# A change to a kernel

A Trainium2 kernel in raw Bass. Each change is traced through the code before it is run; then its result is given, and at the end why.

## The inputs

From the reference program:

~~~python
D_MODEL = 1024
BATCH = 1
SEQ = 256
DEPTH = 2
N_MIXERS = 2
N_RET_LAYERS = (DEPTH + 1) // 2
N_MLA_LAYERS = DEPTH // 2
MIX_WIDTH = D_MODEL
MEM_LEN = 256
MEM_HEADS = 4
MEM_HEAD_DIM = 64
MEM_WIDTH = MEM_HEADS * MEM_HEAD_DIM
TOK_WIDTH = MIX_WIDTH - MEM_WIDTH
RET_HEADS = 6
RET_DK = 128
RET_DV = TOK_WIDTH // RET_HEADS
RET_CHUNK = 128
RET_IN = 4 * TOK_WIDTH + MEM_WIDTH
MLA_HEADS = 6
MLA_NOPE = 64
MLA_ROPE = 32
MLA_DV = TOK_WIDTH // MLA_HEADS
MLA_Q_RANK = 256
MLA_KV_RANK = 128
MLA_IN = MLA_Q_RANK + MLA_KV_RANK + MLA_ROPE + MEM_WIDTH
MLA_SCALE = (MLA_NOPE + MLA_ROPE) ** -0.5
Q_BLOCK = 128
D_FF = 2816
FFN_RES_WEIGHT = 0.5
ROPE_THETA = 10000.0
NORM_EPS = 1e-6
MIX_WIDTH_2 = D_MODEL
ATTN_HEADS = 8
ATTN_HEAD_DIM = 64
ATTN_DIM = ATTN_HEADS * ATTN_HEAD_DIM
CONV_DIM = D_MODEL // 4
CONV_WIDTH = 3
POOL_WINDOWS = (2, 4, 8, 16)
N_POOL_GROUPS = len(POOL_WINDOWS)
POOL_DIM = D_MODEL // 4
POOL_GD = POOL_DIM // N_POOL_GROUPS
RMS_EPS = 1e-6
def setup_inputs(seed=0):
    out = dict(first_inputs(seed))
    for name, value in second_inputs(seed + 1).items():
        if name != "x":
            out[name + "_2"] = value
    return out
def setup_inputs(seed=0):
    import zlib
    import numpy as np
    out = dict(_drawn_inputs(seed))
    spreads = {}
    factors = {'mem_norm': 6.028,
     'ret_head_norm': 7.554,
     'mla_q_norm': 4.536,
     'mla_kv_norm': 3.075,
     'pool_scale_2': 3.431}
    for name, (base, spread) in spreads.items():
        noise = np.random.default_rng([zlib.crc32(name.encode()), seed]).standard_normal(out[name].shape)
        drawn = base * np.exp(spread * noise) if base else spread * noise
        out[name] = __import__('jax').numpy.asarray(drawn.astype(out[name].dtype))
    for name, factor in factors.items():
        out[name] = (out[name] * factor).astype(out[name].dtype)
    return out
~~~

## The kernel

This version passes the check below. Parts that the changes do not touch are left out, as marked.

~~~python
import math
from contextlib import ExitStack
import numpy as np
import concourse.bass as bass
from concourse import mybir
P = 128
S = 256
T = S // P
D = 1024
KD = D // P
FF = 2816
SLOT = 2048
SC = SLOT // KD
RING = 3
CHUNKS = FF // SC
# ... lines 16 to 18 left out
QKW = NOPE + ROPE
MH, MD = 4, 64
# ... lines 21 to 24 left out
N_MEM, N_FFN, N_RET, N_MLA, N_STICK, N_WO = 4, 3 * CHUNKS, 13, 5, 10, 4
SUBLAYERS = ("ffn", "ret", "ffn", "ffn", "mla", "ffn", "ffn", "stick", "ffn", "ffn", "stick", "ffn")
SLOTS_OF = {"ffn": N_FFN, "ret": N_RET + N_WO, "mla": N_MLA + N_WO, "stick": N_STICK + N_WO}
CONST = {}
# ... lines 29 to 46 left out
def constants():
# ... lines 48 to 59 left out
    diag = p < np.arange(P)[None, :]
# ... lines 61 to 70 left out
def build(nc, ins, out):
# ... lines 72 to 74 left out
    with ctx:
        sb = lambda name, shape, dt=f32: ctx.enter_context(nc.sbuf_tensor(name, shape, dt))
        ps = lambda name, n: ctx.enter_context(nc.psum_tensor(name, [P, n], f32))
        sem = lambda name: ctx.enter_context(nc.semaphore(name))
        raw = sb("raw", [P, RING, SLOT])
        w_hi = sb("w_hi", [P, RING, SLOT], f32r)
        w_lo = sb("w_lo", [P, RING, SLOT], f32r)
        x = sb("x", [P, T, D])
        xn = sb("xn", [P, T, D])
        h_both = sb("h_both", [P, KD, 2, S], f32r)
        h_hi, h_lo = h_both[:, :, 0, :], h_both[:, :, 1, :]
        m_hi = sb("m_hi", [P, KD, S], f32r)
        m_lo = sb("m_lo", [P, KD, S], f32r)
        act_hi, act_lo = m_hi[:, 0:2, :], m_lo[:, 0:2, :]
        junk = sb("junk", [P, D], mybir.dt.bfloat16)
        upd = sb("upd", [P, D])
        pre_gain = sb("pre_gain", [P, D])
        post_gain = sb("post_gain", [P, D])
        stat = sb("stat", [P, 32])
        row_scale = sb("row_scale", [P, S])
        row_diag = upd[:, 0:S].rearrange("p (a b) -> p a b", a=T)
        const = sb("const", [P, KEPT])
        minus_half = sb("minus_half", [P, 16])
        mk_T = sb("mk_T", [P, 2, 2, S])
        mv = sb("mv", [P, 2, 2, S])
# ... lines 100 to 105 left out
        cst = lambda name: const[:, CONST[name][0]:CONST[name][1]]
        ident = cst("ident")
# ... lines 108 to 131 left out
        mem_rows = af.take(T, D)
# ... lines 133 to 156 left out
        small = sb("small", [P, 2, 8])
        pool_w = sb("pool_w", [P, 2, P])
        c_gain = sb("c_gain", [P, QR + KVR])
        rope_sw = sb("rope_sw", [P, 2 * S])
        rope_t = sb("rope_t", [P, 2 * S])
        bn = sb("bn", [P, 2 * HEADS_R, 6])
# ... lines 163 to 169 stand in the diff
        down = [ps("down0", 1024), ps("down1", 1024)]
        gate_banks = ps("gate_banks", 1024)
        bank0, bank1 = up_banks[:, 0:512], up_banks[:, 512:1024]
        bank6, bank7 = gate_banks[:, 0:512], gate_banks[:, 512:1024]
        gate_parts = gate_banks[:, :].rearrange("p (a b c) -> p a b c", a=2, b=2)
        up_parts = up_banks[:, :].rearrange("p (a b c) -> p a b c", a=2, b=2)
        row_bank, turn_bank = down[0][:, 0:S], down[1][:, 0:512]
        gemm_bank = [bank0, bank1]
        mid = [down[0][:, 0:512], down[0][:, 512:1024], down[1][:, 0:512], down[1][:, 512:1024]]
# ... lines 179 to 182 left out
        raw_in = [sem(f"raw_in{r}") for r in range(RING)]
        hi_ready, lo_ready = sem("hi_ready"), sem("lo_ready")
        slot_done, first_half = sem("slot_done"), sem("first_half")
# ... lines 186 to 189 left out
        square, update = sem("square"), sem("update")
        post_ss, post_rs, x_new = sem("post_ss"), sem("post_rs"), sem("x_new")
        post_sq = sem("post_sq")
        diag_ready, row_mm, row_ready = sem("diag_ready"), sem("row_mm"), sem("row_ready")
        gate_side_out, gate_summed, up_side_out, up_out = (sem(n) for n in ("gate_side_out", "gate_summed", "up_side_out", "up_out"))
        gate_out, gate_scaled, trig_scaled = sem("gate_out"), sem("gate_scaled"), sem("trig_scaled")
        pre_ss, pre_rs, pre_xn = sem("pre_ss"), sem("pre_rs"), sem("pre_xn")
# ... lines 197 to 203 stand in the diff
        ang_ready, trig_ready, table_ready = sem("ang_ready"), sem("trig_ready"), sem("table_ready")
        expo_ready, decay_ready = sem("expo_ready"), sem("decay_ready")
        evac = sem("evac")
# ... lines 207 to 218 left out
        s_cs, s_min, s_exp, s_out, s_hi, s_lo = (sem(n) for n in ("s_cs", "s_min", "s_exp", "s_out", "s_hi", "s_lo"))
        conv_done, conv_hi, conv_lo = sem("conv_done"), sem("conv_hi"), sem("conv_lo")
# ... lines 221 to 227 stand in the diff
        for kind in SUBLAYERS:
            first_slot.append(n)
            n += SLOTS_OF[kind]
# ... lines 231 to 237 stand in the diff
            if value > 0:
                eng.wait_ge(s, value)
        def linker(eng, s):
            count = [0]
            def link(instruction):
                count[0] += 1
                instruction.then_inc(s, 1)
                eng.wait_ge(s, count[0])
# ... lines 246 to 249 left out
        def _(sp):
            def slot(n, src, width=SLOT, at=None):
                r = n % RING
                m = n if at is None else at
                if at is not None or n >= RING:
                    sp.wait_ge(lo_ready, m - RING + 1)
                dst = raw[:, r, 0:width]
                if len(src.shape) == 3:
                    dst = dst.rearrange("p (a b) -> p a b", a=src.shape[1])
# ... lines 259 to 278 stand in the diff
            slot(3, mem_w(3))
            def tables_in():
                sp.dma_start(const[:, 2 * P:KEPT], ins["const"][:, 2 * P:KEPT]).then_inc(const_in, 16)
                sp.dma_start(offsets, ins["const"][:, KEPT:N_CONST].rearrange("p (a b) -> p a b", a=2)).then_inc(small_in, 16)
                sp.dma_start(pos_row[:, :], ins["positions"][0, :].partition_broadcast(P)).then_inc(small_in, 16)
                sp.dma_start(pos_col[:, :], ins["positions"][0, :].rearrange("(t p) -> p t", p=P), allow_slow_non_contiguous=True).then_inc(small_in, 16)
                sp.dma_start(lgd[:, :], ins["ret_log_decay"].rearrange("a b c -> (a b c)").partition_broadcast(P)).then_inc(small_in, 16)
                sp.dma_start(hgain[:, :], ins["ret_head_norm"].rearrange("a b c -> (a b c)").partition_broadcast(P)).then_inc(small_in, 16)
                sp.dma_start(c_gain[:, 0:QR], ins["mla_q_norm"][0, :].partition_broadcast(P)).then_inc(small_in, 16)
                sp.dma_start(c_gain[:, QR:QR + KVR], ins["mla_kv_norm"][0, :].partition_broadcast(P)).then_inc(small_in, 16)
# ... lines 289 to 367 left out
        def _(pe):
            mm, tr = nc.tensor.matmul, nc.tensor.transpose
# ... lines 370 to 397 left out
            def gemm_rows_into(n, o, t, k_tiles, width, c0, n_cols, hi, lo):
                r = n % RING
                for i, k in enumerate(k_tiles):
                    c = i * width + c0
                    ts = slice(t * P, (t + 1) * P)
# ... lines 403 to 405 left out
                    last = mm(o, lo[:, k, ts], w_hi[:, r, c:c + n_cols], start=False, stop=end)
                return last
            def rows_of(n, bank, t, hi=h_hi, lo=h_lo):
                return gemm_rows_into(n, bank[:, t * S:(t + 1) * S], t, range(KD), SC, 0, SC, hi, lo)
            def gemm_rows(n, bank):
                take(n)
# ... lines 412 to 429 stand in the diff
                    last = mm(o, hi[:, k, ts], w_lo[:, (n + s) % RING, k * SC:(k + 1) * SC], start=False, stop=(k == KD - 1))
                return last
            def both_slots(w, n, k):
                r = sorted((n % RING, (n + 1) % RING))
                return w[:, r[0]:r[1] + 1:r[1] - r[0], k * SC:(k + 1) * SC]
            def high_both(n, bank, p, t, hi, lo):
                pe.wait_ge(hi_ready, n + 2)
                o, ts = bank[:, :].rearrange("p (a b) -> p a b", a=2), slice(t * P, (t + 1) * P)
                for a, done in ((hi, h_hi_done), (lo, h_lo_done)):
                    for k in range(KD):
                        if k % 4 == 0:
                            pe.wait_ge(done, 4 * p + 2 * t + k // 4 + 1)
                        mm(o, a[:, k, ts], both_slots(w_hi, n, k), start=(a is hi and k == 0), stop=False)
            def low_both(n, bank, t, hi, ks=range(KD)):
                o, ts = bank[:, :].rearrange("p (a b) -> p a b", a=2), slice(t * P, (t + 1) * P)
                for k in ks:
                    last = mm(o, hi[:, k, ts], both_slots(w_lo, n, k), start=False, stop=(k == KD - 1))
                return last
            def first_slots(p, n, banks, hi=h_hi, lo=h_lo, second=lambda: None):
# ... lines 449 to 464 stand in the diff
                    take(n)
                    if p == 1:
# ... lines 467 to 469 left out
                    low_both(n, banks[0], 0, hi, range(KD // 2))
# ... lines 471 to 473 left out
                    low_both(n, banks[0], 0, hi, range(KD // 2, 3 * KD // 4))
                    take(n + 1)
                    low_both(n, banks[0], 0, hi, range(3 * KD // 4, KD)).then_inc(first_half, 1)
                second()
# ... lines 478 to 487 stand in the diff
                for j in range(2):
                    for part, (a, w) in enumerate(((hi, w_hi), (hi, w_lo), (lo, w_hi))):
                        for c in halves:
                            last = mm(down[t][:, c * 512:(c + 1) * 512], a[:, k0 + j, ts],
                                      w[:, r, j * D + c * 512:j * D + (c + 1) * 512],
                                      start=(first and j == 0 and part == 0), stop=(end and j == 1 and part == 2))
                return last
            def gemm_down(n, k0, first, at=None, second=lambda: None):
# ... lines 496 to 500 left out
                last.then_inc(slot_done, 1)
            def down_tail(n, k0s, p, ready=lambda i: None):
                for t in range(T):
                    for i in range(TAIL - 1):
# ... lines 505 to 508 left out
                        if t == T - 1:
                            last.then_inc(slot_done, 1)
# ... lines 511 to 514 left out
                    for c in range(2):
                        last = down_of(n + i, k0s[i], t, m_hi, m_lo, False, True, (c,))
                        last.then_inc(*((slot_done, 1) if (t, c) == (T - 1, 1) else (down_done, 1)))
                        if (t, c) == (T - 1, 0) and p <= U:
# ... lines 519 to 527 stand in the diff
                wait(pe, a_exp, 2 * (a - 1))
                for t in range(T):
                    last = mm(banks[0][a % 2][:, t * S:(t + 1) * S], q[:, t * P:(t + 1) * P], k, start=True, stop=True)
                last.then_inc(a_scores, 1)
            def prob_turn(head, banks=early):
                a = head[0]
                pe.wait_ge(a_norm, a + 1)
                wait(pe, a_probT, a - 1)
                if banks is late:
                    wait(pe, a_lo, a - 1)
# ... lines 538 to 624 left out
            evacs = [0]
            def next_bank():
                e = evacs[0]
                evacs[0] += 1
                wait(pe, evac, e - 1)
                return gemm_bank[e % 2]
            def keep_warm(count):
                for i in range(count):
                    mm(bank1, h_lo[:, 0, 0:P], h_both[:, 0, :, :].rearrange("p a b -> p (a b)"), start=True, stop=True)
# ... lines 634 to 644 stand in the diff
            take(3)
            bank = next_bank()
            cols_of(3, bank, m_hi, m_lo, tiles=(0,))
            turn(1, 0)
            cols_of(3, bank, m_hi, m_lo, tiles=(1,)).then_inc(slot_done, 1)
            pe.wait_ge(evac, evacs[0] - 1)
            ffns, sticks = 0, 0
            for u, kind in enumerate(SUBLAYERS):
                b = first_slot[u]
# ... lines 654 to 660 stand in the diff
                        pe.wait_ge(act_lo_done, e + 1 + i)
                        gemm_down(n + 1, 0, False, at + 1)
                        pe.wait_ge(up_out, g1 + i)
# ... lines 664 to 683 left out
                    ffns += 1
                    continue
# ... lines 686 to 692 stand in the diff
                        bank = next_bank()
                        take(b + j)
                        for half in range(2):
# ... lines 696 to 699 left out
                            if half == 1:
                                last.then_inc(slot_done, 1)
                            at = (j, half)
                            if at == (4, 0):
                                pe.wait_ge(evac, N_MEM + 4)
# ... lines 705 to 712 left out
                elif kind == "mla":
                    first_slots(u + 1, b, [next_bank() for t in range(T)])
                    gemm_cols(b + 2, next_bank())
                    mem = list(mem_heads(1, MH))
# ... lines 717 to 751 left out
                    for i in range(6):
# ... lines 753 to 763 left out
                        src = q_nat if i < 3 else k_nat
# ... lines 765 to 776 left out
                else:
                    c0 = 4 * sticks
# ... lines 779 to 787 left out
                    def pair_sums(s):
# ... lines 789 to 791 left out
                        tri, ones = cst("tri"), cst("ones")
# ... lines 793 to 798 left out
                    def pair_out(s):
                        pe.wait_ge(s_exp, c0 + s + 1)
                        wait(pe, s_lo, c0 + s - 1)
                        bank = (bank6, bank7)[s % 2]
                        for g in range(2):
                            h = 2 * s + g
                            o = slice(64 * g, 64 * g + 64)
                            mm(bank[o, 0:S], s_v[:, 0, h * AD:(h + 1) * AD], z_a[:, g, 0:S], start=True, stop=False)
# ... lines 807 to 813 stand in the diff
                        if tile == 0:
                            take(b + j)
                        last = cols_of(b + j, bank, tiles=(tile,))
                        if tile == 1:
                            last.then_inc(slot_done, 1)
                    bank = next_bank()
                    half_slot(4, 0, bank)
                    pe.wait_ge(evac, evacs[0] - 1)
# ... lines 822 to 867 left out
                def stick_ready(i):
                    s, count = ((pool_lo, 2 * sticks), (conv_lo, sticks), (s_lo, 4 * sticks))[i]
# ... lines 870 to 880 left out
        def _(sc):
            act_fn = nc.scalar.activation
# ... lines 883 to 892 left out
            def junk_free():
                wait(sc, square, squares[0])
            squares = [0]
            def high(n, at=None, base=None, width=SLOT):
                m = n if at is None else at
                if at is None:
                    sc.wait_ge(raw_in[n % RING], 16 * (n // RING + 1))
                    wait(sc, slot_done, n - RING + 1)
                else:
                    i, n0 = base
                    sc.wait_ge(raw_in[n0 % RING], i * 16 + 16 * (n0 // RING + 1))
                    sc.wait_ge(slot_done, m - RING + 1)
                r = n % RING
# ... lines 906 to 911 stand in the diff
                else:
                    sc.wait_ge(x_new, 4 * (p - 2) + 2 * t + 2)
# ... lines 914 to 936 stand in the diff
                else:
                    sc.wait_ge(down_done, 3 * u + 2 * t + c + 1)
                half = 1.0 if u % 3 == 1 else 0.5
                parts = [stat[:, i + t:i + t + 1] for i in (10, 14)]
                junk_free()
                act_fn(junk[:, c * 512:(c + 1) * 512], down[t][:, c * 512:(c + 1) * 512], ACT.Square, scale=D ** -0.5 / half,
                       accum_out=parts[c]).then_inc(post_sq, 1)
                sc.wait_ge(post_sq, 4 * u + 2 * t + c + 1)
                if c == 0:
                    act_fn(parts[0], parts[0], ACT.Copy, bias=EPS / half ** 2).then_inc(square, 1)
# ... lines 947 to 949 left out
            def between(u):
# ... lines 951 to 966 left out
                pre_sum(u + 2, 1)
            evacs = [0]
            def copy_out(n, dst, func=ACT.Copy, scale=1.0, width=SC):
                sc.wait_ge(slot_done, n + 1)
                src = gemm_bank[evacs[0] % 2][:, :].rearrange("p (a b) -> p a b", a=2)[:, :, 0:width]
                act_fn(dst, src, func, scale=scale).then_inc(evac, 1)
# ... lines 973 to 984 stand in the diff
                sc.wait_ge(slot_done, n + 1)
                sc.wait_ge(pre_rs, 2 * (u + 1) + 2)
                src = gemm_bank[evacs[0] % 2][:, :].rearrange("p (a b) -> p a b", a=2)
                for dst, c0, c1 in dsts:
                    for t in range(T):
                        last = act_fn(dst[:, t, :], src[:, t, c0:c1], func, scale=scale_of(t))
                last.then_inc(evac, 1)
                evacs[0] += 1
            def head_high(head, banks=early):
                a, _, parts, k = head
                sc.wait_ge(a_out, a + 1)
                act_fn(m_hi[parts, k, :], banks[2][a % 2][parts, 0:S], ACT.Copy).then_inc(a_hi, 1)
            def head_exp(head, banks=early):
                a, scale, _, _ = head
                sc.wait_ge(a_max, a + 1)
                wait(sc, a_turned, a - 1)
                for t in range(T):
                    act_fn(prob[:, a % 2, t * S:(t + 1) * S], banks[0][a % 2][:, t * S:(t + 1) * S], ACT.Exp, bias=sm[:, a % 2, t, 1:2],
                           scale=scale_of(t) if scale is None else scale, accum_out=sm[:, a % 2, t, 2:3]).then_inc(a_exp, 1)
# ... lines 1004 to 1019 left out
            def mem_heads(a0):
                return [(a0 + h, None, slice(64 * (h % 2), 64 * (h % 2) + 64), 6 + h // 2) for h in range(MH)]
            def mem_step(heads, i):
                first, second = heads[0:2], heads[2:4]
                todo = {0: ((head_exp, first),), 2: ((prob_copy, first), (head_exp, second)), 4: ((head_high, first),),
                        5: ((prob_copy, second),), 7: ((head_high, second),)}
# ... lines 1026 to 1050 stand in the diff
                act_fn(trig[:, 0, :], ang[:, 3, :], ACT.Sin).then_inc(trig_ready, 1)
                act_fn(trig[:, 1, :], ang[:, 2, :], ACT.Sin).then_inc(trig_ready, 1)
            ffns, sticks = 0, 0
            for u, kind in enumerate(SUBLAYERS):
                b = first_slot[u]
                if kind == "ffn":
                    e, g0, g1 = CHUNKS * ffns, (CHUNKS - 1) * ffns, (CHUNKS - 2) * ffns
                    def side(parts, dst, s, n):
                        sc.wait_ge(slot_done, n)
                        act_fn(dst, parts[:, :, 1, :], ACT.Copy).then_inc(s, 1)
                    def silu(i):
                        sc.wait_ge(gate_out, g0 + i)
                        act_fn(silu_g, silu_g, ACT.Silu).then_inc(silu_done, 1)
# ... lines 1064 to 1105 left out
                else:
                    if kind == "ret":
                        mem = mem_heads(0)
# ... lines 1109 to 1148 left out
                    elif kind == "mla":
# ... lines 1150 to 1164 left out
                        mem = mem_heads(MH)
# ... lines 1166 to 1182 left out
                        def qk_copy(i):
                            sc.wait_ge(qk_turned, i + 1)
                            dst = (mq_T if i < 3 else mk2_T)[0:QKW, 2 * (i % 3):2 * (i % 3) + 2, :]
# ... lines 1186 to 1201 left out
                    else:
                        c0 = 4 * sticks
# ... lines 1204 to 1261 left out
        def _(ve):
            v = nc.vector
            link = linker(ve, dve_link)
            def low(n, at=None, width=SLOT):
                ve.wait_ge(hi_ready, (n if at is None else at) + 1)
                r = n % RING
                v.tensor_tensor(w_lo[:, r, 0:width], raw[:, r, 0:width], w_hi[:, r, 0:width].bitcast(f32), ALU.subtract).then_inc(lo_ready, 1)
            def low_of(n, c0, c1):
                ve.wait_ge(hi_ready, n + 1)
                r, h = n % RING, slice(c0, c1)
                return v.tensor_tensor(w_lo[:, r, h], raw[:, r, h], w_hi[:, r, h].bitcast(f32), ALU.subtract)
            def low_second_half(n):
                ve.wait_ge(hi_ready, n + 1)
                ve.wait_ge(low_begun, U_OF[n])
                r, h, q = n % RING, slice(SLOT // 2, 3 * SLOT // 4), slice(3 * SLOT // 4, SLOT)
# ... lines 1277 to 1301 stand in the diff
            def pre_low(p, t):
# ... lines 1303 to 1308 stand in the diff
            def post_gained(u, t, c):
                ve.wait_ge(post_in, 16 * (u + 1))
                ve.wait_ge(post_sq, 4 * u + 2 * t + c + 1)
                if t == 1:
                    ve.wait_ge(x_new, 4 * u + c + 1)
                h = slice(c * 512, (c + 1) * 512)
                v.tensor_tensor(upd[:, h], down[t][:, h], post_gain[:, h], ALU.mult).then_inc(update, 1)
            def post_add(u, t):
                ve.wait_ge(post_rs, 2 * u + t + 1)
                for c in range(2):
                    h = slice(c * 512, (c + 1) * 512)
                    ve.wait_ge(update, 4 * u + 2 * t + c + 1)
                    v.scalar_tensor_tensor(x[:, t, h], upd[:, h], stat[:, 12 + t:13 + t], x[:, t, h], ALU.mult, ALU.add).then_inc(x_new, 1)
# ... lines 1322 to 1349 left out
            def head_max(head, banks=early):
                a, scale, _, _ = head
# ... lines 1352 to 1404 left out
            def angles_end():
                a0, a1, a2, a3 = (ang[:, j, :] for j in range(4))
                pi = float(np.nextafter(np.float32(math.pi), np.float32(0)))
                link(v.tensor_scalar(a2, a2, -pi, pi, ALU.max, ALU.min))
# ... lines 1409 to 1433 stand in the diff
            for u, kind in enumerate(SUBLAYERS):
                b = first_slot[u]
                if kind == "ffn":
                    e, g0, g1 = CHUNKS * ffns, (CHUNKS - 1) * ffns, (CHUNKS - 2) * ffns
                    def gate(i):
# ... lines 1439 to 1443 left out
                        ve.wait_ge(row_ready, ROWS_BEFORE[u] + 1)
                        v.tensor_tensor(sums, sums, row_scale[:, :].unsqueeze(1).broadcast_to([P, 2, S]), ALU.mult).then_inc(gate_out, 1)
# ... lines 1446 to 1512 left out
                else:
                    if kind == "ret":
                        mem = mem_heads(0)
# ... lines 1516 to 1585 left out
                    elif kind == "mla":
# ... lines 1587 to 1612 left out
                        mem = mem_heads(MH)
# ... lines 1614 to 1648 left out
                    else:
                        c0 = 4 * sticks
# ... lines 1651 to 1653 left out
                        def slot_out(j):
# ... lines 1655 to 1658 left out
                            src = gemm_bank[(outs + j) % 2][:, :].rearrange("p (a b) -> p a b", a=2)
# ... lines 1660 to 1734 left out
        def _(gp):
# ... lines 1736 to 1738 left out
            def pre_root(p, t):
                gp.wait_ge(pre_ss, 2 * p + t + 1)
                g.tensor_tensor(stat[:, 4 + t:5 + t], stat[:, t:t + 1], half[:, 0:1], ALU.pow).then_inc(pre_rs, 1)
            def post_root(u, t):
                gp.wait_ge(post_ss, 2 * u + t + 1)
                g.tensor_tensor(stat[:, 12 + t:13 + t], stat[:, 8 + t:9 + t], half[:, 0:1], ALU.pow).then_inc(post_rs, 1)
            def load_gain(buf, s, src):
                gp.dma_start(buf[:, :], src.partition_broadcast(P)).then_inc(s, 16)
            def low_first_half(u):
                n = first_slot[u + 1] + 1
                gp.wait_ge(hi_ready, n + 1)
                gp.wait_ge(slot_done, n - RING + 1)
                r, h = n % RING, slice(0, SLOT // 2)
                g.tensor_tensor(w_lo[:, r, h], raw[:, r, h], w_hi[:, r, h].bitcast(f32), ALU.subtract).then_inc(low_begun, 1)
            def gain_row(u, i):
# ... lines 1754 to 1772 stand in the diff
            gp.wait_ge(small_in, SMALL_FIRST)
            for h in range(HEADS_R):
                e = decay[:, h, :]
                g.tensor_scalar(e, offsets[:, 0, :], lgd[:, h:h + 1], None, ALU.mult)
                link(g.tensor_scalar(rope_t[:, :], offsets[:, 1, :], lgd[:, HEADS_R + h:HEADS_R + h + 1], None, ALU.mult))
                last = g.tensor_tensor(e, e, rope_t[:, :], ALU.add)
# ... lines 1779 to 1785 stand in the diff
            g.tensor_scalar(trig[:, 1, 0:S], trig[:, 1, 0:S], cst("sign"), None, ALU.mult).then_inc(table_ready, 1)
            sticks = 0
            for u, kind in enumerate(SUBLAYERS):
                if kind == "ret":
                    for j in range(6):
                        gp.wait_ge(rope_swapped, j + 1)
                        gp.wait_ge(evac, N_MEM + 4 + j + 1)
                        gp.wait_ge(trig_scaled, 1)
                        link(g.tensor_tensor(rope_sw[:, :].rearrange("p (a b) -> p a b", a=2), rope_sw[:, :].rearrange("p (a b) -> p a b", a=2),
                                             trig[:, 1:2, 0:S].broadcast_to([P, 2, S]), ALU.mult))
                        gp.wait_ge(rope_cos, j + 1)
                        dst = (r_q if j < 3 else r_k)[:, 2 * (j % 3):2 * (j % 3) + 2, :]
# ... lines 1798 to 1812 left out
                elif kind == "stick":
# ... lines 1814 to 1816 left out
                    for i, w in enumerate(WINDOWS):
                        src, dst, sh = sums[i], sums[i + 1], w // 2
# ... lines 1819 to 1839 left out
def kernel(**inputs):
# ... lines 1841 to 1845 left out
    ins = {key[3:]: nc.dram_tensor(key, a.shape, mybir.dt.from_np(a.dtype), kind="ExternalInput").ap()
# ... lines 1847 to 1850 left out
~~~

## The check

Each version is built for the chip and then run in the instruction-level simulator with its race detector on. The run must end, and the outputs must be finite and agree with the reference within bounds. A version can fail by a data race, a semaphore race, a deadlock, NaN or inf, wrong values, a read of memory that it has not written, or a refusal by the build. The simulator fills memory that was never written with NaN and refuses most reads of bytes that still belong to an earlier tile.

## Change 1, to the kernel above

~~~diff
--- before.py
+++ after.py
@@ -163,7 +163,8 @@
         mean_var = sb("mean_var", [P, 2 * HEADS_R, 2])
         r_rs = sb("r_rs", [P, 2 * HEADS_R])
         sm = sb("sm", [P, 2, 2, 4])
-        gain_ones = upd[0:1, 0:P]
+        mem_gain = sb("mem_gain", [KD, P])
+        mem_gain_col = sb("mem_gain_col", [P, KD])
         c_hi, c_lo = h_hi[:, 0:3, :], h_lo[:, 0:3, :]
         hgain = sb("hgain", [P, TOK])
         up_banks = ps("up_banks", 1024)
@@ -197,7 +198,9 @@
         turned, h_hi_done, h_lo_done = sem("turned"), sem("h_hi_done"), sem("h_lo_done")
         const_in, x_in, small_in = sem("const_in"), sem("x_in"), sem("small_in")
         ident_in, mem_in = sem("ident_in"), [sem("mem_in0"), sem("mem_in1")]
-        w0_half_in, w0_half_hi, w0_half_lo, half_set = sem("w0_half_in"), sem("w0_half_hi"), sem("w0_half_lo"), sem("half_set")
+        mem_half_in = sem("mem_half_in")
+        half_in, half_hi = [sem("w0_half_in"), sem("w1_half_in")], [sem("w0_half_hi"), sem("w1_half_hi")]
+        w0_half_lo, half_set = sem("w0_half_lo"), sem("half_set")
         pre_in, post_in = sem("pre_in"), sem("post_in")
         out_done = sem("out_done")
         dve_link, pool_link, act_link = sem("dve_link"), sem("pool_link"), sem("act_link")
@@ -221,7 +224,7 @@
         pool_d, pool_mm, pool_hi, pool_lo = sem("pool_d"), sem("pool_mm"), sem("pool_hi"), sem("pool_lo")
         pool_w_zero = sem("pool_w_zero")
         warm_set = sem("warm_set")
-        mem_gain_in, mem_gain_mm = sem("mem_gain_in"), sem("mem_gain_mm")
+        mem_gain_in, mem_gain_mm, mem_gain_out = sem("mem_gain_in"), sem("mem_gain_mm"), sem("mem_gain_out")
         low_begun, low_mid = sem("low_begun"), sem("low_mid")
         block = ctx.enter_context(nc.Block())
         first_slot, n = [], N_MEM
@@ -231,7 +234,7 @@
         N_SLOTS = n
         U = len(SUBLAYERS)
         U_OF = {first_slot[u + 1] + 1: u + 1 for u in range(U - 1)}
-        ROWS_BEFORE = [sum(k != "mla" for k in SUBLAYERS[:u]) for u in range(U)]
+        ROWS_BEFORE = [1 + sum(k != "mla" for k in SUBLAYERS[:u]) for u in range(U)]
         def side_of(n, s):
             return s if n % RING < (n + 1) % RING else 1 - s
         def wait(eng, s, value):
@@ -259,20 +262,23 @@
                 sp.dma_start(dst, src).then_inc(raw_in[r], 16)
             def mem_w(j):
                 return cols(ins["mem_w_kv"][j % 2], SC if j < 2 else 0, SC)
-            def mem_in_of(t):
-                sp.dma_start(mem_rows[:, t, :], ins["mem"][0, t * P:(t + 1) * P, :]).then_inc(mem_in[t], 16)
-            def first_half_slot(c):
-                src = mem_w(0)[:, 4 * c:4 * c + 4, :]
-                dst = raw[:, 0, c * SLOT // 2:(c + 1) * SLOT // 2].rearrange("p (a b) -> p a b", a=4)
-                sp.dma_start(dst, src).then_inc((w0_half_in, raw_in[0])[c], 16)
-            sp.dma_start(post_gain[0:1, :], ins["mem_norm"][0:D].unsqueeze(0)).then_inc(mem_gain_in, 16)
-            mem_in_of(0)
+            def mem_half(c):
+                h = slice(c * 512, (c + 1) * 512)
+                sp.dma_start(mem_rows[:, 0, h], ins["mem"][0, 0:P, h]).then_inc((mem_half_in, mem_in[0])[c], 16)
+            def slot_half(j, c):
+                src = mem_w(j)[:, 4 * c:4 * c + 4, :]
+                dst = raw[:, j, c * SLOT // 2:(c + 1) * SLOT // 2].rearrange("p (a b) -> p a b", a=4)
+                sp.dma_start(dst, src).then_inc((half_in[j], raw_in[j])[c], 16)
+            mem_half(0)
+            sp.dma_start(mem_gain[:, :], ins["mem_norm"].rearrange("(k p) -> k p", p=P)).then_inc(mem_gain_in, 16)
             sp.dma_start(const[:, 0:2 * P], ins["const"][:, 0:2 * P]).then_inc(ident_in, 16)
-            mem_in_of(1)
+            mem_half(1)
             for c in range(2):
-                first_half_slot(c)
-            for j in range(1, 3):
-                slot(j, mem_w(j))
+                slot_half(0, c)
+            sp.dma_start(mem_rows[:, 1, :], ins["mem"][0, P:S, :]).then_inc(mem_in[1], 16)
+            for c in range(2):
+                slot_half(1, c)
+            slot(2, mem_w(2))
             for t in range(T):
                 sp.dma_start(x[:, t, :], ins["x"][0, t * P:(t + 1) * P, :]).then_inc(x_in, 16)
             sp.wait_ge(w0_half_lo, 1)
@@ -412,18 +418,14 @@
                 for t in range(T):
                     last = rows_of(n, bank, t)
                 last.then_inc(slot_done, 1)
-            def high_passes(n, s, bank, p, t, hi, lo):
+            def high_passes(n, s, bank, t):
                 o, ts = bank[:, side_of(n, s) * SC:(side_of(n, s) + 1) * SC], slice(t * P, (t + 1) * P)
-                for k in range(KD):
-                    if n + s == 0 and k == 0:
-                        pe.wait_ge(w0_half_hi, 1)
-                    elif k == (4 if n + s == 0 else 0):
-                        pe.wait_ge(hi_ready, n + s + 1)
-                    w = w_hi[:, (n + s) % RING, k * SC:(k + 1) * SC]
-                    if k % 4 == 0:
-                        pe.wait_ge(h_lo_done, 4 * p + 2 * t + k // 4 + 1)
-                    mm(o, hi[:, k, ts], w, start=(k == 0), stop=False)
-                    mm(o, lo[:, k, ts], w, start=False, stop=False)
+                for a, done in ((m_hi, h_hi_done), (m_lo, h_lo_done)):
+                    for k in range(KD):
+                        if k % 4 == 0:
+                            pe.wait_ge(done, 2 * t + k // 4 + 1)
+                            pe.wait_ge(*((half_hi[s], 1) if k == 0 else (hi_ready, n + s + 1)))
+                        mm(o, a[:, k, ts], w_hi[:, (n + s) % RING, k * SC:(k + 1) * SC], start=(a is m_hi and k == 0), stop=False)
             def low_pass(n, s, bank, t, hi, ks=range(KD)):
                 o, ts = bank[:, side_of(n, s) * SC:(side_of(n, s) + 1) * SC], slice(t * P, (t + 1) * P)
                 for k in ks:
@@ -449,16 +451,20 @@
                 if p == 0:
                     turn(p, 0)
                     keep_warm(WARM[2])
-                    high_passes(n, 0, banks[0], p, 0, hi, lo)
-                    turn(p, 1)
-                    for c in range(2):
-                        pe.wait_ge(*((w0_half_lo, 1) if c == 0 else (lo_ready, 1)))
-                        low_pass(n, 0, banks[0], 0, hi, range(c * KD // 2, (c + 1) * KD // 2))
-                    high_passes(n, 1, banks[0], p, 0, hi, lo)
-                    high_both(n, banks[1], p, 1, hi, lo)
+                    for t in range(T):
+                        high_passes(n, 0, banks[t], t)
+                        if t == 0:
+                            turn(p, 1)
+                        for c in range(2):
+                            pe.wait_ge(*((w0_half_lo, 1) if c == 0 else (lo_ready, 1)))
+                            last = low_pass(n, 0, banks[t], t, hi, range(c * KD // 2, (c + 1) * KD // 2))
+                    last.then_inc(slot_done, 1)
+                    for t in range(T):
+                        high_passes(n, 1, banks[t], t)
                     take(n + 1)
                     low_pass(n, 1, banks[0], 0, hi).then_inc(first_half, 1)
-                    low_both(n, banks[1], 1, hi).then_inc(slot_done, 2)
+                    spread_scale(0, mid[2], 1)
+                    low_pass(n, 1, banks[1], 1, hi).then_inc(slot_done, 1)
                     return
                 else:
                     high_both(n, banks[0], p, 0, hi, lo)
@@ -478,10 +484,10 @@
                 high_both(n, banks[1], p, 1, hi, lo)
                 take(n + 1)
                 low_both(n, banks[1], 1, hi).then_inc(slot_done, 2)
-            def spread_scale(u):
-                pe.wait_ge(diag_ready, ROWS_BEFORE[u] + 1)
+            def spread_scale(p, bank, count):
+                pe.wait_ge(diag_ready, count)
                 for t in range(T):
-                    last = mm(row_bank[:, t * P:(t + 1) * P], cst("ones"), row_diag[:, t, :], start=True, stop=True)
+                    last = mm(bank[:, t * P:(t + 1) * P], cst("ones"), row_diag[:, t, :], start=True, stop=True)
                 last.then_inc(row_mm, 1)
             def down_of(n, k0, t, hi, lo, first, end, halves=range(2)):
                 r, ts = n % RING, slice(t * P, (t + 1) * P)
@@ -519,9 +525,14 @@
                             turn(p, 0)
             def turn(p, t):
                 for c in range(2):
-                    pe.wait_ge(pre_xn, 4 * p + 2 * t + c + 1)
+                    if p:
+                        pe.wait_ge(pre_xn, 4 * (p - 1) + 2 * t + c + 1)
+                    else:
+                        pe.wait_ge((mem_half_in if (t, c) == (0, 0) else mem_in[t]), 16)
+                        wait(pe, h_lo_done, 2 * (t - 1) + c + 1)
+                    src = xn if p else mem_rows
                     for k in range(4):
-                        last = tr((bank6, bank7)[c][:, k * P:(k + 1) * P], xn[:, t, (4 * c + k) * P:(4 * c + k + 1) * P], ident)
+                        last = tr((bank6, bank7)[c][:, k * P:(k + 1) * P], src[:, t, (4 * c + k) * P:(4 * c + k + 1) * P], ident)
                     last.then_inc(turned, 1)
             def scores(head, banks=early):
                 a, q, k, _, _ = head
@@ -634,11 +645,9 @@
             pe.wait_ge(warm_set, 1)
             keep_warm(WARM[0])
             pe.wait_ge(mem_gain_in, 16)
-            for c in range(2):
-                last = mm(down[0][:, c * 512:(c + 1) * 512], gain_ones[0:1, :], post_gain[0:1, c * 512:(c + 1) * 512], start=True, stop=True)
-            last.then_inc(mem_gain_mm, 1)
+            pe.wait_ge(ident_in, 16)
+            tr(mid[0][:, 0:KD], mem_gain[:, :], ident[0:KD, 0:KD]).then_inc(mem_gain_mm, 1)
             keep_warm(WARM[1])
-            pe.wait_ge(ident_in, 16)
             first_slots(0, 0, [next_bank() for t in range(T)], m_hi, m_lo)
             take(2)
             cols_of(2, next_bank(), m_hi, m_lo).then_inc(slot_done, 1)
@@ -654,7 +663,7 @@
                 if kind == "ffn":
                     e, g0, g1 = CHUNKS * ffns, (CHUNKS - 1) * ffns, (CHUNKS - 2) * ffns
                     first_slots(u + 1, b, gemm_bank, second=lambda: pe.wait_ge(evac, evacs[0]))
-                    spread_scale(u)
+                    spread_scale(u + 1, row_bank, ROWS_BEFORE[u] + 1)
                     def chunk(n, i, at=None):
                         pe.wait_ge(gate_out, g0 + i)
                         gemm_pair(n, gate_banks, at)
@@ -686,7 +695,7 @@
                 if kind == "ret":
                     mem = list(mem_heads(0, 0))
                     first_slots(u + 1, b, [next_bank() for t in range(T)])
-                    spread_scale(u)
+                    spread_scale(u + 1, row_bank, ROWS_BEFORE[u] + 1)
                     for j in range(2, N_RET):
                         if 6 <= j < 12:
                             pe.wait_ge(rope_cos, j - 5)
@@ -807,7 +816,7 @@
                             last = mm(bank[o, P:S], s_v[:, 1, h * AD:(h + 1) * AD], z_a[:, g, S:CAUSAL], start=False, stop=True)
                         last.then_inc(s_out, 1)
                     first_slots(u + 1, b, [next_bank() for t in range(T)])
-                    spread_scale(u)
+                    spread_scale(u + 1, row_bank, ROWS_BEFORE[u] + 1)
                     for j in (2, 3):
                         gemm_cols(b + j, next_bank())
                     def half_slot(j, tile, bank):
@@ -906,6 +915,8 @@
                 act_fn(w_hi[:, r, 0:width], raw[:, r, 0:width], ACT.Copy).then_inc(hi_ready, 1)
             def pre_sum(p, t):
                 if p == 0:
+                    if t == 0:
+                        sc.wait_ge(mem_half_in, 16)
                     sc.wait_ge(mem_in[t], 16)
                 elif p == 1:
                     sc.wait_ge(x_in, 16 * T)
@@ -914,23 +925,30 @@
                 square_sum((mem_rows if p == 0 else x)[:, t, :], stat[:, t:t + 1], pre_ss, D ** -0.5, EPS)
             def scale_of(t):
                 return stat[:, 4 + t:5 + t]
-            def row_copy():
+            def row_copy(bank=None):
                 rows[0] += 1
                 sc.wait_ge(row_mm, rows[0])
-                act_fn(row_scale[:, :], row_bank, ACT.Copy).then_inc(row_ready, 1)
+                if rows[0] == 2:
+                    sc.wait_ge(evac, N_MEM)
+                act_fn(row_scale[:, :], row_bank if bank is None else bank[:, 0:S], ACT.Copy).then_inc(row_ready, 1)
             rows = [0]
             def pre_high_half(p, t, c):
-                dst = m_hi if p == 0 else h_hi
                 sc.wait_ge(turned, 4 * p + 2 * t + c + 1)
-                act_fn(dst[:, 4 * c:4 * c + 4, t * P:(t + 1) * P],
+                if p == 0:
+                    for k in range(4 * c, 4 * c + 4):
+                        last = act_fn(m_hi[:, k, t * P:(t + 1) * P], (bank6, bank7)[c][:, (k % 4) * P:(k % 4 + 1) * P], ACT.Copy,
+                                      scale=mem_gain_col[:, k:k + 1])
+                    last.then_inc(h_hi_done, 1)
+                    return
+                act_fn(h_hi[:, 4 * c:4 * c + 4, t * P:(t + 1) * P],
                        (bank6, bank7)[c][:, :].rearrange("p (k t) -> p k t", k=4), ACT.Copy).then_inc(h_hi_done, 1)
             def pre_high(p, t):
                 for c in range(2):
                     pre_high_half(p, t, c)
-            def first_high(c):
-                sc.wait_ge((w0_half_in, raw_in[0])[c], 16)
+            def first_high(j, c):
+                sc.wait_ge((half_in[j], raw_in[j])[c], 16)
                 h = slice(c * SLOT // 2, (c + 1) * SLOT // 2)
-                act_fn(w_hi[:, 0, h], raw[:, 0, h], ACT.Copy).then_inc((w0_half_hi, hi_ready)[c], 1)
+                act_fn(w_hi[:, j, h], raw[:, j, h], ACT.Copy).then_inc((half_hi[j], hi_ready)[c], 1)
             def post_half(u, t, c):
                 if (t, c) == (T - 1, 1):
                     sc.wait_ge(slot_done, first_slot[u] + SLOTS_OF[SUBLAYERS[u]])
@@ -973,12 +991,11 @@
                 evacs[0] += 1
             def first_out(t, n, p, dsts):
                 sc.wait_ge(*((first_half, p + 1) if t == 0 else (slot_done, n + 2)))
-                if p:
-                    sc.wait_ge(pre_rs, 2 * p + t + 1)
+                sc.wait_ge(pre_rs, 2 * p + t + 1)
                 bank = gemm_bank[evacs[0] % 2]
                 for dst, s, c0, c1 in dsts:
                     at = side_of(n, s) * SC
-                    last = act_fn(dst, bank[:, at + c0:at + c1], ACT.Copy, scale=scale_of(t) if p else 1.0)
+                    last = act_fn(dst, bank[:, at + c0:at + c1], ACT.Copy, scale=scale_of(t))
                 last.then_inc(evac, 1)
                 evacs[0] += 1
             def rows_out(n, u, dsts, func=ACT.Copy):
@@ -1026,25 +1043,30 @@
                 for step, pair in todo.get(i, ()):
                     for head in pair:
                         step(head)
-            for t in range(T):
-                pre_sum(0, t)
+            sc.wait_ge(mem_gain_mm, 1)
+            act_fn(mem_gain_col[:, :], mid[0][:, 0:KD], ACT.Copy).then_inc(mem_gain_out, 1)
+            sc.wait_ge(mem_gain_out, 1)
             for c in range(2):
                 pre_high_half(0, 0, c)
-                first_high(c)
-            high(1)
+            for c in range(2):
+                first_high(0, c)
+            pre_sum(0, 0)
             pre_high(0, 1)
+            for c in range(2):
+                first_high(1, c)
+            pre_sum(0, 1)
             high(2)
-            for n in range(N_MEM):
-                if n == 3:
-                    pre_high(1, 0)
-                if n < 2:
-                    first_out(n, 0, 0, [(mv[:, s, n, :], s, 0, SC) for s in range(2)])
-                else:
-                    copy_out(n, mk_T[:, n % 2, :, :])
+            for n in range(2):
+                if n == 1:
+                    row_copy(mid[2])
+                first_out(n, 0, 0, [(mv[:, s, n, :], s, 0, SC) for s in range(2)])
                 high(n + 3)
-                if n == 0:
-                    for t in range(T):
-                        pre_sum(1, t)
+            for t in range(T):
+                pre_sum(1, t)
+            evacs[0] += 2
+            pre_high(1, 0)
+            high(5)
+            high(6)
             pre_high(1, 1)
             def tables():
                 sc.wait_ge(ang_ready, 1)
@@ -1277,25 +1299,19 @@
                 v.tensor_tensor(w_lo[:, r, h], raw[:, r, h], w_hi[:, r, h].bitcast(f32), ALU.subtract).then_inc(low_mid, 1)
                 v.tensor_tensor(w_lo[:, r, q], raw[:, r, q], w_hi[:, r, q].bitcast(f32), ALU.subtract).then_inc(lo_ready, 1)
             def pre_scale(p, t):
-                if p:
-                    ve.wait_ge(pre_in, 16 * p)
-                else:
-                    ve.wait_ge(mem_gain_mm, 1)
-                if p == 0:
-                    ve.wait_ge(pre_rs, 2 * p + t + 1)
+                ve.wait_ge(pre_in, 16 * p)
                 if p == 1:
                     ve.wait_ge(x_in, 16 * T)
                 for c in range(2):
                     h = slice(c * 512, (c + 1) * 512)
-                    wait(ve, turned, 4 * (p - 1) + 2 * t + c + 1)
-                    if p == 0:
-                        last = v.scalar_tensor_tensor(xn[:, t, h], mem_rows[:, t, h], stat[:, 4 + t:5 + t], down[0][:, h], ALU.mult, ALU.mult)
-                    else:
-                        wait(ve, x_new, 4 * (p - 2) + 2 * t + c + 1)
-                        last = v.tensor_tensor(xn[:, t, h], x[:, t, h], pre_gain[:, h], ALU.mult)
-                    last.then_inc(pre_xn, 1)
+                    if p > 1:
+                        ve.wait_ge(turned, 4 * (p - 1) + 2 * t + c + 1)
+                        ve.wait_ge(x_new, 4 * (p - 2) + 2 * t + c + 1)
+                    v.tensor_tensor(xn[:, t, h], x[:, t, h], pre_gain[:, h], ALU.mult).then_inc(pre_xn, 1)
             def diag(u):
                 ve.wait_ge(pre_rs, 2 * (u + 1) + 2)
+                if u == 0:
+                    ve.wait_ge(row_mm, 1)
                 for t in range(T):
                     last = v.tensor_scalar(row_diag[:, t, :], ident, stat[:, 4 + t:5 + t], None, ALU.mult)
                 last.then_inc(diag_ready, 1)
@@ -1303,6 +1319,13 @@
                 hi, lo = (m_hi, m_lo) if p == 0 else (h_hi, h_lo)
                 for c in range(2):
                     ve.wait_ge(h_hi_done, 4 * p + 2 * t + c + 1)
+                    if p == 0:
+                        for k in range(4 * c, 4 * c + 4):
+                            sl = (slice(None), k, slice(t * P, (t + 1) * P))
+                            last = v.scalar_tensor_tensor(lo[sl], (bank6, bank7)[c][:, (k % 4) * P:(k % 4 + 1) * P], mem_gain_col[:, k:k + 1],
+                                                          hi[sl].bitcast(f32), ALU.mult, ALU.subtract)
+                        last.then_inc(h_lo_done, 1)
+                        continue
                     sl = (slice(None), slice(4 * c, 4 * c + 4), slice(t * P, (t + 1) * P))
                     v.tensor_tensor(lo[sl], (bank6, bank7)[c][:, :].rearrange("p (k t) -> p k t", k=4),
                                     hi[sl].bitcast(f32), ALU.subtract).then_inc(h_lo_done, 1)
@@ -1409,25 +1432,30 @@
                 link(v.tensor_scalar(a1, a2, -1.0, None, ALU.mult))
                 link(v.tensor_tensor(a1, a1, a2, ALU.max))
                 v.tensor_scalar(a3, a1, -1.0, math.pi / 2, ALU.mult, ALU.add).then_inc(ang_ready, 1)
-            v.memset(gain_ones[:, :], 1.0)
             v.memset(h_both[:, 0, :, :].bitcast(f32), 0.0).then_inc(warm_set, 1)
-            for t in range(T):
-                pre_scale(0, t)
+            ve.wait_ge(mem_gain_out, 1)
             pre_low(0, 0)
             ve.wait_ge(hi_ready, 1)
             h = slice(SLOT // 2, SLOT)
             v.tensor_tensor(w_lo[:, 0, h], raw[:, 0, h], w_hi[:, 0, h].bitcast(f32), ALU.subtract).then_inc(lo_ready, 1)
             pre_low(0, 1)
+            ve.wait_ge(ident_in, 16)
             low(1)
+            diag(-1)
             low(2)
             low(3)
             for t in range(T):
                 pre_scale(1, t)
-            low(4)
-            low(5)
-            for t in range(T):
-                pre_low(1, t)
-            ve.wait_ge(ident_in, 16)
+            ve.wait_ge(row_ready, 1)
+            for n in (2, 3):
+                ve.wait_ge(slot_done, n + 1)
+                v.tensor_tensor(mk_T[:, n % 2, :, :], gemm_bank[n % 2].rearrange("p (a b) -> p a b", a=2),
+                                row_scale[:, :].unsqueeze(1).broadcast_to([P, 2, S]), ALU.mult).then_inc(evac, 1)
+                if n == 2:
+                    low(4)
+                    low(5)
+                    pre_low(1, 0)
+            pre_low(1, 1)
             diag(0)
             low(6)
             ffns, sticks = 0, 0
@@ -1754,19 +1782,19 @@
                 l, f = u // 3, u % 3
                 return ins["norm_gains"][l, 2 * f + i, :] if l < 2 else ins["norm_g_2"][l - 2, 2 * f + i, :]
             def load_pre_gain(p):
-                wait(gp, pre_xn, 4 * p)
+                wait(gp, pre_xn, 4 * (p - 1))
                 load_gain(pre_gain, pre_in, gain_row(p - 1, 0))
             def load_post_gain(u):
                 wait(gp, x_new, 4 * u)
                 load_gain(post_gain, post_in, gain_row(u, 1))
             g.memset(half[:, :], -0.5).then_inc(half_set, 1)
             gp.wait_ge(half_set, 1)
+            load_gain(pre_gain, pre_in, gain_row(0, 0))
+            gp.wait_ge(half_hi[0], 1)
+            h = slice(0, SLOT // 2)
+            g.tensor_tensor(w_lo[:, 0, h], raw[:, 0, h], w_hi[:, 0, h].bitcast(f32), ALU.subtract).then_inc(w0_half_lo, 1)
             for t in range(T):
                 pre_root(0, t)
-            gp.wait_ge(w0_half_hi, 1)
-            h = slice(0, SLOT // 2)
-            g.tensor_tensor(w_lo[:, 0, h], raw[:, 0, h], w_hi[:, 0, h].bitcast(f32), ALU.subtract).then_inc(w0_half_lo, 1)
-            load_gain(pre_gain, pre_in, gain_row(0, 0))
             for t in range(T):
                 pre_root(1, t)
             gp.wait_ge(const_in, 16)
@@ -1779,7 +1807,6 @@
                 last.then_inc(expo_ready, 1)
                 gp.wait_ge(expo_ready, h + 1)
             g.memset(pool_w[:, :, :], 0.0).then_inc(pool_w_zero, 1)
-            gp.wait_ge(pre_xn, 4)
             load_post_gain(0)
             load_pre_gain(2)
             gp.wait_ge(trig_ready, 2)
~~~

### Trace

1. Hunks in order.
- `gain_ones` goes; SBUF `mem_gain [8,128]` and `mem_gain_col [128,8]` arrive.
- `mem_half_in`, `half_in[2]`, `half_hi[2]` and `mem_gain_out` are new; `ROWS_BEFORE` gains 1.
- SP: mem tile 0 and slots 0 and 1 load in halves; `mem_norm` loads as `[8,128]`.
- PE: `high_passes` runs hi, then lo; `first_slots` p=0 finishes slot 0 (`slot_done` 1) before slot 1; `spread_scale(0, mid[2], 1)` added; `turn` reads `mem_rows` at p=0; the gain is transposed into `mid[0]`.
- ACT: row copy with a bank, gain scaling in `pre_high_half`, `first_high(j, c)`, new start-up order, `evacs[0] += 2` in place of two copies.
- DVE: `pre_scale` only for p≥1, `diag(-1)`, gain in `pre_low`, and `mk_T` copies incrementing `evac`.
- Pool: `pre_xn` counts down by 4, the half-slot subtraction before the roots, one `pre_xn` wait removed.

2. Gain path. `tr(mid[0][:, 0:KD], mem_gain[:, :], ident[0:KD, 0:KD])` takes 8x128 to 128x8, after `mem_gain_in` and `ident_in` reach 16. ACT waits `mem_gain_mm`, copies, and itself waits `mem_gain_out` before using the scalar; DVE waits the same semaphore. The DVE `scalar_tensor_tensor` has one PSUM tensor (bank6/7) and one SBUF tensor (`m_hi`), so the Trainium skill's limit of one PSUM tensor input per VectorE instruction holds. Column k holds gains 128k to 128k+127, matching transposed block k. Values are right.

3. Banks 6 and 7. Does `turn(0,1)` overwrite a bank still being read? It waits `h_lo_done` 1 for c=0 and 2 for c=1, and each of those DVE reads followed ACT's read through `h_hi_done`. For `turn(1,0)`, PE has already waited `h_lo_done` 4 in `high_passes(n, 0, banks[1], 1)`. Closed.

4. Slots 0 and 1. `half_hi[j]` marks the first half; `hi_ready` reaches 1 and 2 after the second halves. `low(1)` waits `hi_ready` 2, behind both ACT halves in a strict FIFO. Slot 3 overwrites raw 0 after `w0_half_lo` 1 and `lo_ready` 1. `high(3)` waits `slot_done` 1, now given after both row tiles of slot 0. Closed.

5. PSUM flags. In bank0, slot 0 fills columns 0:256 and ends its group before slot 1 starts columns 256:512; bank1 likewise. The later `start` clears bits, not data, so finished sums stay. Closed.

6. `pre_xn`. p=1 gives 1 to 4; `turn(1,0)` waits 1, 2; `load_pre_gain(2)` waits 4; p=2 gives 5 to 8, after `turned` 5 to 8. The removed Pool wait guarded `post_gain`, which no longer carries `mem_norm`. Closed.

7. Statistics and row scale. `diag(-1)` waits `pre_rs` 2; `spread_scale(0, mid[2], 1)` waits `diag_ready` 1; ACT waits `row_mm` 1. `pre_sum(1, t)` follows that row copy on ACT, so `stat` 4 and 5 are not rewritten under the diagonal. `diag(0)` waits `row_mm` 1 before rewriting `row_diag`. The position of "ones" in the constants is left out; whether `ident_in` covers it cannot be settled from print. The second row copy waits `evac` 4, so `row_scale` is not replaced under DVE's reads.

8. Deadlock? ACT reaches `high(3)` through `first_half` 1 and `pre_rs` 1; PE's `first_half` needs `lo_ready` 2 from `low(1)`, which needs `hi_ready` 2, given earlier on ACT. `row_copy(mid[2])` needs `pre_rs` 2, from `pre_sum(0,1)`, also earlier on ACT. `low(4)` needs `high(4)`, which needs `slot_done` 2; `low(5)` needs `high(5)`, behind `turned` 6, which needs `pre_xn` 2 from DVE before that point. No cycle.

9. `evac`, whose first four increments now come from two producers. Increments: ACT `first_out(0)` (A0), ACT `first_out(1)` (A1), DVE n=2 (D2), DVE n=3 (D3). PE's `next_bank` does `wait(pe, evac, e - 1)`: e=2 waits 1 for bank0, e=3 waits 2 for bank1. The wait at e=3 is meant to show A1 done, since A1 reads bank1, where `first_slots` left row tile 1. Can D2 supply the second count instead?
D2 waits `ve.wait_ge(row_ready, 1)` and `ve.wait_ge(slot_done, n + 1)`, that is 3. `row_ready` 1 comes from `row_copy(mid[2])`, issued on ACT before `first_out(1)`. `slot_done` 3 comes from `cols_of(2, ...)`, which needed `evac` 1 only, plus `take(2)`.

10. Another path from A1 to D2? DVE's last wait on ACT's slot work before D2 is in `low(3)`, on `hi_ready` 4, from `high(3)`, issued before `first_out(1)`. `high(4)` follows A1, but `low(4)` sits after D2. `pre_scale(1, t)` waits `pre_in` and `x_in` only. `take(3)` on PE rests on the same `low(3)`. No edge leads from A1 to D2.

11. Consequence by numbers: after A0 `evac` is 1. PE ends slot 2, `slot_done` is 3. If ACT has done the row copy but its two copies of bank1 are still running, D2 may raise `evac` to 2. PE passes the e=3 wait and `cols_of(3, ...)` overwrites bank1 while A1 reads it. In the version before, all four increments came from ACT in order, so 2 meant A1. Timing makes A1 likely earlier, because slot 2's matmuls separate `slot_done` 2 from 3, but timing is no ordering.

12. Later counts: the wait for 3 before `first_slots(1, ...)` has the same mixture, {A0, D2, D3} or {A0, A1, D2}; the wait for 4 needs all. The second row copy's wait is safe.

13. Weighing. Arithmetic, slots, banks 6 and 7 and deadlock close. The fault is the `evac` wait at 2, which A1 or D2 can meet with nothing ordering the two. A checker of semaphore ordering should meet it first; the bank1 overwrite is only its consequence on an unlikely schedule. The forecast is a semaphore race on `evac`.

Verdict before the run: it fails with a semaphore race (chance of passing: 12 in 100).

### Result

The version failed with a semaphore race.

~~~text
SemaphoreRace: DVE (I-8968) increments semaphore 161:evac from 2 to 3 and is not ordered after PE (I-873)'s wait for it >= 2, which can be met by Activation (I-7133) (incremented it to 2) and also by this update: on hardware the wait may pass after either.
~~~

## Trying a fix

Steps 9 to 11 found this: PE's `evac` wait for 2 can be met by ACT's second `first_out` or by DVE's n=2 increment, I-8968. DVE must first wait for `evac` 2, which only the two ACT copies can supply; one wait before the loop covers both its increments.

~~~diff
--- before.py
+++ after.py
@@ -1448,4 +1448,5 @@
                 pre_scale(1, t)
             ve.wait_ge(row_ready, 1)
+            ve.wait_ge(evac, 2)
             for n in (2, 3):
                 ve.wait_ge(slot_done, n + 1)
~~~

Before DVE's first increment only ACT's two copies can raise `evac`, so the counts 1 to 4 become A0, A1, D2, D3. The second copy needs `slot_done` 2 and `pre_rs` 2, and nothing DVE issues after the new wait, so no cycle appears. Later ACT increments follow its wait for `evac` 4. The remaining risk is a fault the first report hid, such as the place of "ones" or a row count in left-out lines. Chance of passing: 84 in 100.

The patched version passed the check.

The run confirms that the added wait removes the race and exposes no second fault; the patched version was not run on a chip. The patch cures the fault. It gives up the overlap of DVE's n=2 `mk_T` multiply with ACT's second `first_out`. A semaphore of DVE's own for the `mk_T` multiplies, with PE and ACT waiting on both counts and the later `evac` counts lowered by two, would keep that overlap, at the price of more edits; that version was not run.

## Why change 1 failed

Where every increment adds 1, as on `evac`, a wait for a count stands for particular work only when every increment it does not count is ordered after the wait, or after the increments it does count. This rule decides the case for `wait(pe, evac, e - 1)` at e = 3. Before the change all four increments came from ACT copies in FIFO order.

A chip can be harmed: PE would write bank1 while ACT reads it, and the Trainium skill calls that a PSUM collision with wrong reads. How often that timing occurs was not run.

The trace in hindsight. Steps 9 to 11 decided it and match the message. Step 12 is false in "{A0, D2, D3}": D3 cannot precede A1, because `low(4)` stands before D3 and waits `hi_ready` 5, from `high(4)`, which follows `first_out(1)` on ACT's FIFO. At the wait for 3 the counted set is therefore A0, A1, D2 in some order, even without the patch. Step 7's remark on where "ones" lies rested on left-out lines; the patched version's run raised no objection there.

To carry over. When more than one engine increments a counting semaphore, list for each wait which subset of increments can reach its value. Then check that every increment outside the intended set is ordered after the wait, or after the increments that the wait is meant to count. The order may come from any chain of waits.
